# A change to a kernel

A Trainium2 kernel in Tile. Each change is traced through the code before it is run; then its result is given, and at the end why.

## The inputs

From the reference program:

~~~python
D_MODEL = 2048
BATCH = 1
SEQ = 256
DEPTH = 1
HG_HEADS = 16
HG_KDIM = 128
HG_VDIM = 128
HG_WIDTH = HG_HEADS * HG_KDIM
HG_CHUNK = 64
ATTN_GROUPS = ((128, 1), (512, 4), (2048, 16))
ATTN_HEADS_PER_GROUP = 4
HEAD_DIM = 128
ATTN_WIDTH = len(ATTN_GROUPS) * ATTN_HEADS_PER_GROUP * HEAD_DIM
ATTN_OUT = ATTN_HEADS_PER_GROUP * HEAD_DIM
ROPE_THETA = 10000.0
D_FF = 5632
CONV_WIDTH = 3
NORM_EPS = 1e-6
NEG_INF = -1e30
IN_COLS = 4 * HG_WIDTH + 3 * ATTN_WIDTH + 2 * D_MODEL
kernel_name = "hybrid_hgrn2_dilated_attn_convffn"
_drawn_inputs = setup_inputs
def setup_inputs(seed: int = 0) -> dict:
    key = jax.random.key(seed)
    ks = jax.random.split(key, 14)
    nrm = jax.random.normal
    f32 = jnp.float32
    return {
        'x': nrm(ks[0], (BATCH, SEQ, D_MODEL), f32),
        'norm1_g': 1.0 + 0.02 * nrm(ks[1], (DEPTH, D_MODEL), f32),
        'w_in': nrm(ks[2], (DEPTH, D_MODEL, IN_COLS), f32) * D_MODEL ** -0.5,
        'hg_lb_param': 0.5 * nrm(ks[3], (DEPTH + 1, HG_WIDTH), f32),
        'hg_norm_g': 1.0 + 0.02 * nrm(ks[4], (DEPTH, HG_VDIM), f32),
        'w_proj_a': nrm(ks[5], (DEPTH, HG_WIDTH, D_MODEL), f32) * HG_WIDTH ** -0.5,
        'w_proj_b': nrm(ks[6], (DEPTH, ATTN_OUT, D_MODEL), f32) * ATTN_OUT ** -0.5,
        'w_out': nrm(ks[7], (DEPTH, D_MODEL, D_MODEL), f32) * D_MODEL ** -0.5,
        'norm2_g': 1.0 + 0.02 * nrm(ks[8], (DEPTH, D_MODEL), f32),
        'w_up': nrm(ks[9], (DEPTH, D_MODEL, 2 * D_FF), f32) * D_MODEL ** -0.5,
        'conv_w': nrm(ks[10], (DEPTH, CONV_WIDTH, 2 * D_FF), f32) * CONV_WIDTH ** -0.5,
        'conv_b': 0.01 * nrm(ks[11], (DEPTH, 2 * D_FF), f32),
        'w_down': nrm(ks[12], (DEPTH, D_FF, D_MODEL), f32) * D_FF ** -0.5,
        'norm_f_g': 1.0 + 0.02 * nrm(ks[13], (D_MODEL,), f32),
    }
def setup_inputs(seed=0):
    import zlib
    import numpy as np
    out = dict(_drawn_inputs(seed))
    spreads = {}
    factors = {'norm1_g': 4.896,
     'hg_lb_param': 2.831,
     'hg_norm_g': 7.983,
     'norm2_g': 15.652,
     'conv_b': 30.554,
     'norm_f_g': 7.728}
    for name, (base, spread) in spreads.items():
        noise = np.random.default_rng([zlib.crc32(name.encode()), seed]).standard_normal(out[name].shape)
        drawn = base * np.exp(spread * noise) if base else spread * noise
        out[name] = __import__('jax').numpy.asarray(drawn.astype(out[name].dtype))
    for name, factor in factors.items():
        out[name] = (out[name] * factor).astype(out[name].dtype)
    return out
~~~

## The kernel

This version passes the check below. Parts that the changes do not touch are left out, as marked.

~~~python
import math
from collections import deque
from contextlib import ExitStack, contextmanager
import numpy as np
import concourse.bass as bass
import concourse.tile as tile
from concourse import mybir
from concourse._compat import with_exitstack
F32 = mybir.dt.float32
F32R = mybir.dt.float32r
U8 = mybir.dt.uint8
AF = mybir.ActivationFunctionType
ALU = mybir.AluOpType
AX = mybir.AxisListType
P = 128
T = 256
D = 2048
KD = D // P
NJ = D // 512
NH = 16
HG = 4
NGRP = NH // HG
C = HG * T
AG = 3
AH = 4
DFF = 5632
NFF = DFF // P
FB = 4
NBLK = NFF // FB
DOWN = {b: [(j, b - 2 - (b + 1) % 2, b - (b + 1) % 2) for j in ((0, 1) if b % 2 else (2, 3))] for b in range(3, NBLK)}
DOWN[1] = [(0, 0, 1), (1, 0, 1)]
DOWN[2] = [(2, 0, 1), (3, 0, 1)]
DOWN[NBLK - 1] += [(j, NBLK - 2, NBLK - 1) for j in range(NJ)]
UP_PAIRS = "SSPSSPSP"
EPS = 1e-6
UNIT = 16
HIDDEN_WAIT = 2
STAGES = 8
LOOKAHEAD = 2
SIDE_US = 1.8
ALIGN = 8
WARM = 12
START_X = {0: ((2, 4),), 1: ((4, 8),), 2: ((8, 12),), 3: ((12, 16),)}
def up_modes(b):
    return {0: "PPPSSPSP", 1: "SPPSSPSP", 2: "SPPSSPSP"}.get(b, UP_PAIRS)
BOTH = (0, 1)
def up_order(b):
    return {0: (0, 1, 2, 5, 3, 7, 4, 6), 1: (1, 0, 2, 3, 5, 4, 6, 7), 2: (1, 0, 2, 3, 5, 4, 6, 7)}.get(b, tuple(range(KD // 2)))
def stream_spec():
    spec, modes = [], {}
    def stat(name, col, k0, nk):
        for k in range(k0, k0 + nk):
            spec.append((name, k * P, col))
    def mov(name, col, k0, nk):
        for k in range(k0, k0 + nk):
            for c in range(4):
                spec.append((name, k * P, col + c * P))
    def pairs(name, n1, n2, k0, modes_of, order):
        for i in order:
            mode = modes_of[i]
            assert len(spec) % UNIT == 0
            k2, k1 = k0 + 2 * i, k0 + 2 * i + 1
            modes[len(spec) // UNIT] = mode
            blocks = [(k1, n1), (k2, n1), (k2, n2), (k1, n2)] if mode == "S" else [(k1, n1), (k2, n1), (k1, n2), (k2, n2)]
            for k, n in blocks:
                for c in range(4):
                    spec.append((name, k * P, n + c * P))
    o_q, o_f, o_i, o_g = 0, 2048, 4096, 6144
    o_aq, o_ak, o_av, o_ga, o_gb = 8192, 9728, 11264, 12800, 14848
    for k in range(KD):
        for base in (o_av, o_aq):
            for c in range(AH):
                spec.append(("w_in", k * P, base + c * P))
    for h in range(AH):
        stat("w_in", o_ak + h * P, 0, KD)
    for j in range(1, AG):
        for base in (o_aq, o_ak):
            for h in range(AH):
                stat("w_in", base + (j * AH + h) * P, 0, KD)
        mov("w_in", o_av + j * 512, 0, KD)
    for g in range(NGRP):
        for base in (o_f, o_q):
            for h in range(HG):
                stat("w_in", base + (g * HG + h) * P, 0, KD)
        mov("w_in", o_i + g * 512, 0, KD)
        mov("w_in", o_g + g * 512, 0, KD)
    for base in (o_ga, o_gb):
        for j in range(NJ):
            mov("w_in", base + j * 512, 0, KD)
    for j in range(NJ):
        mov("w_proj_b", j * 512, 0, AH)
        mov("w_proj_a", j * 512, 0, KD)
    for j in range(NJ):
        mov("w_out", j * 512, 0, KD)
    for b in range(NBLK):
        pairs("w_up", b * 512, DFF + b * 512, 0, up_modes(b), up_order(b))
        for j, b0, b1 in DOWN.get(b, ()):
            mov("w_down", j * 512, b0 * FB, (b1 - b0) * FB)
    for j in range(NJ):
        mov("w_down", j * 512, (NBLK - 1) * FB, FB)
    assert len(spec) % UNIT == 0
    return spec, modes
NUNITS = len(stream_spec()[0]) // UNIT
MODES = stream_spec()[1]
ADDS = sum(mode == "S" for mode in MODES.values())
ADD_FROM, ADD_SPAN = 44, 120
ORDER = np.concatenate([np.arange(P), np.arange(T - 1, P - 1, -1)])
def block_mask(b):
    p = np.arange(P)[:, None]
    m = np.repeat(np.arange(2), P // 2)[None, :]
    n = np.tile(np.repeat(np.arange(P // (2 * b)), b), 2)[None, :]
    return ((p // (2 * b) == n) & ((p // b) % 2 == m)).astype(np.float32)
LEVELS = (1, 2, 4, 8, 16, 32, 64)
def constants():
    half = P // 2
    inv = np.exp(np.float32(-math.log(10000.0)) * np.arange(half, dtype=np.float32) * np.float32(2.0 / P))
    ang = np.arange(T, dtype=np.float32)[:, None] * inv.astype(np.float32)[None, :]
    cos, sin = np.cos(ang).T, np.sin(ang).T
    rope = np.stack([np.concatenate([cos, cos], 0), np.concatenate([-sin, sin], 0)], 1).astype(np.float32)
    t, s = ORDER[:, None], ORDER[None, :]
    am = []
    for window, dil in ((128, 1), (512, 4), (2048, 16)):
        ok = (t >= s) & ((t - s) % dil == 0) & ((t - s) // dil <= window // dil)
        am.append(np.where(ok, 0.0, -1e30).astype(np.float32))
    levels = [block_mask(b) for b in LEVELS]
    return {
# ... lines 127 to 131 left out
PARAMS = [
    ("g2", KD), ("lb0", NH), ("lb1", NH), ("hn", 1),
    ("cw0", 2 * NFF), ("cw1", 2 * NFF), ("cw2", 2 * NFF), ("cb", 2 * NFF),
]
POFF = {}
# ... lines 137 to 140 left out
NPAR = _o
@with_exitstack
def hybrid_block(ctx, tc, x_p, x_t, weights, g1, gf, params, c_rope, c_mask0, c_mask1, c_level, out):
    nc = tc.nc
    vec, act, pe = nc.vector, nc.scalar, nc.tensor
    const = ctx.enter_context(tc.tile_pool(name="const", bufs=1))
    smp = ctx.enter_context(tc.tile_pool(name="smp", bufs=1))
    align = ctx.enter_context(tc.tile_pool(name="align", bufs=1))
    nc.gpsimd.memset(align.tile([P, ALIGN], F32, name="align"), 0.0)
    wp = ctx.enter_context(tc.tile_pool(name="wp", bufs=1))
    sb = ctx.enter_context(tc.tile_pool(name="sb", bufs=1))
    early = ExitStack()
    sbe = early.enter_context(tc.tile_pool(name="sbe", bufs=1))
    ps8 = ctx.enter_context(tc.tile_pool(name="ps8", bufs=1, space=bass.MemoryType.PSUM))
    turn = [0, 0]
    def w4(shape, name, dt=F32):
        return sb.tile([P] + list(shape), dt, tag="w4", name=name, bufs=18)
    def stage(name):
        return late["stage"].tile([P, 512], F32, tag="o2", name=name, bufs=6 if "pool" in late else STAGES - 2)
    def w1(name, n=T, dt=F32):
        return sbe.tile([P, n], dt, tag="w1", name=name, bufs=8)
    def e4(shape, name):
        return sbe.tile([P] + list(shape), F32, tag="e4", name=name, bufs=4)
    def small(shape, name, tag, bufs=2):
        return smp.tile([P] + list(shape), F32, tag=tag, name=name, bufs=bufs)
    def bank(i, name):
        return ps8.tile([P, 512], F32, tag=f"b{i}", name=name)
    def main_bank(name):
        turn[0] += 1
        return bank((turn[0] - 1) % 4, name)
    def side_bank(name):
        turn[1] += 1
        return bank(4 + (turn[1] - 1) % 4, name)
    g1s = const.tile([P, KD], F32, name="g1s")
    ones = const.tile([P, P], F32, name="ones")
    nc.gpsimd.memset(ones, 1.0)
    eps = const.tile([P, 1], F32, name="eps")
    nc.gpsimd.memset(eps, EPS)
    c15 = const.tile([P, 1], F32, name="c15")
    nc.gpsimd.memset(c15, 1.5)
    par = const.tile([P, NPAR], F32, name="par")
    rope = const.tile([P, 2, T], F32, name="rope")
    ident = const.tile([P, P], F32, name="ident")
    def pc(name, i=0):
        return par[:, POFF[name][0] + i : POFF[name][0] + i + 1]
    raws, splits, late = {}, {}, {}
    dram = ctx.enter_context(tc.tile_pool(name="dram", bufs=1, space=bass.MemoryType.DRAM))
    loaded, ready, to_add = [], {}, deque(sorted(u for u, mode in MODES.items() if mode == "S"))
    def add_blocks():
        if not to_add:
            return
        u = to_add.popleft()
        ready[u] = q = dram.tile([P, 512], F32, tag=f"q1_{u}", name=f"q1_{u}")
        b = [weights[u, :, i * 512 : (i + 1) * 512] for i in range(4)]
        with in_turn(loaded[-1]):
            nc.sync.dma_start(q, b[3])
        nc.gpsimd.dma_start(q, b[0], accum_op=ALU.add)
    ring = [0]
    last = [None, None]
    @contextmanager
    def in_turn(*instructions):
        with ExitStack() as stack:
            for i in instructions:
                stack.enter_context(tc.issue_after(i.ins))
            yield
    act.activation(small([1], "early", "tab", 1), eps, AF.Copy)
    xt = [w4([4, T], f"xt{q}") for q in range(4)]
    def load_x(k0, k1):
        for q in range(k0 // 4, (k1 - 1) // 4 + 1):
            a, b = max(k0, 4 * q), min(k1, 4 * q + 4)
            nc.sync.dma_start(xt[q][:, a - 4 * q : b - 4 * q, :], x_p[:, a:b, :])
    def load(u):
        if u >= NUNITS or u in raws:
            return
        r = wp.tile([P, UNIT * P], F32, tag="raw", name=f"raw{u}", bufs=3)
        n = (4, 2)[u] if u < 2 else 1
        w = UNIT * P // n
        if MODES.get(u) == "S":
            nc.sync.dma_start(r[:, : 3 * 512], weights[u, :, : 3 * 512])
            nc.sync.dma_start(r[:, 3 * 512 :], ready[u])
            n = 0
        for q in range(n):
            l = (nc.sync if u or q else act).dma_start(r[:, q * w : (q + 1) * w], weights[u, :, q * w : (q + 1) * w])
        if n:
            loaded.append(l)
        raws[u] = r
        for k0, k1 in START_X.get(u, ()):
            load_x(k0, k1)
        if u == 3:
            nc.sync.dma_start(ident, c_level[:, len(LEVELS) * P :])
            nc.sync.dma_start(rope, c_rope)
            nc.sync.dma_start(par, params)
    xu = [sbe.tile([P, 2, 2, T], F32R, tag="xu", name=f"xu{i}", bufs=KD // 2) for i in range(KD // 2)]
    def x_pair(k):
        return xu[k // 2][:, k % 2].rearrange("p a t -> p (a t)")
    def split_x(k):
        src, dst, g = xt[k // 4][:, k % 4], xu[k // 2][:, k % 2], g1s[:, k : k + 1]
        act.activation(dst[:, 0], src, AF.Copy, scale=g)
        vec.scalar_tensor_tensor(dst[:, 1], src, g, dst[:, 0].bitcast(F32), op0=ALU.mult, op1=ALU.subtract)
    def two_parts(hi, lo, src):
        act.activation(hi, src, AF.Copy)
        vec.tensor_tensor(lo, src, hi.bitcast(F32), op=ALU.subtract)
    def pair_tile(name):
        more = late.get("pool")
        n = ring[0] % (6 if more else 4)
        ring[0] = (n + 1) if more else (n + 1) % 4
        pool, bufs = (wp, 4) if n < 4 else (more, 2)
        return pool.tile([P, 2, 1024], F32R, tag="pair", name=name, bufs=bufs)
    def split_s(u):
        r = raws[u].rearrange("p (b n) -> p b n", b=4)
        pool = late["pool"]
        def parts(name, src):
            t = pair_tile(name)
            hi, lo = t[:, 0].rearrange("p (b n) -> p b n", b=2), t[:, 1].rearrange("p (b n) -> p b n", b=2)
            two_parts(hi, lo, src)
            return [(hi[:, i], lo[:, i]) for i in range(2)]
        b11, b21 = parts(f"sa{u}", r[:, 0:2])
        q2 = pool.tile([P, 512], F32, tag="q", name=f"q{u}", bufs=1)
        vec.tensor_tensor(q2, r[:, 2], r[:, 3], op=ALU.add)
        b22, q1 = parts(f"se{u}", r[:, 2:4])
        vec.tensor_tensor(r[:, 0], q2, r[:, 0], op=ALU.subtract)
        vec.tensor_tensor(r[:, 1], q2, r[:, 1], op=ALU.add)
        q3, q4 = parts(f"sf{u}", r[:, 0:2])
        g = pool.tile([P, 2, 512], F32R, tag="sg", name=f"sg{u}", bufs=1)
        two_parts(g[:, 0], g[:, 1], q2)
        splits[u] = {"11": b11, "21": b21, "22": b22, "q3": q3, "q1": q1, "q4": q4, "q2": (g[:, 0], g[:, 1])}
    def split(u):
        if u >= NUNITS or u in splits:
            return
        load(u)
        if MODES.get(u) == "S":
            split_s(u)
            return
        parts = []
        half = UNIT * P // 2
        for s in range(2):
            if u == NUNITS - NJ:
                hi, lo = w4([half], f"hi{u}_{s}", F32R), w4([half], f"lo{u}_{s}", F32R)
            else:
                t = pair_tile(f"hl{u}_{s}")
                hi, lo = t[:, 0], t[:, 1]
            n = 2 if u == 0 else 1
            w = half // n
            for q in range(n):
                raw = raws[u][:, s * half + q * w : s * half + (q + 1) * w]
                if u < KD // 2 and q == 0:
                    split_x(2 * u + s)
                last[0] = act.activation(hi[:, q * w : (q + 1) * w], raw, AF.Copy)
                last[1] = vec.tensor_tensor(lo[:, q * w : (q + 1) * w], raw, hi[:, q * w : (q + 1) * w].bitcast(F32), op=ALU.subtract)
            parts.append((hi, lo))
        splits[u] = parts
    ones_r = const.tile([P, P], F32R, name="ones_r")
    vec.tensor_copy(ones_r, ones)
    warm = side_bank("warm")
    for _ in range(WARM):
        pe.matmul(warm[:, :P], ones, ones, start=True, stop=True)
    pos = [0]
    side = deque()
    debt = [0.0]
    def pump(us):
        debt[0] += us
        while side and debt[0] > 0:
            try:
                debt[0] -= next(side[0])
            except StopIteration:
                side.popleft()
        if not side:
            debt[0] = min(debt[0], 0.0)
    def drain():
        while side:
            for _ in side[0]:
                pass
            side.popleft()
        debt[0] = 0.0
    def begin_unit(u):
        for v in range(u, u + LOOKAHEAD + 1):
            split(v)
        load(u + LOOKAHEAD + 1)
        pump(SIDE_US)
        if u >= ADD_FROM and (u - ADD_FROM) * ADDS // ADD_SPAN < ADDS:
            while len(to_add) > ADDS - 1 - (u - ADD_FROM) * ADDS // ADD_SPAN:
                add_blocks()
    def next_pair():
        u = pos[0] // UNIT
        begin_unit(u)
        pos[0] += UNIT
        if MODES[u] == "S":
            return splits[u]
        (h0, l0), (h1, l1) = splits[u]
        return {
            n: (h[:, i * 512 : (i + 1) * 512], l[:, i * 512 : (i + 1) * 512])
            for n, h, l, i in (("11", h0, l0, 0), ("21", h0, l0, 1), ("12", h1, l1, 0), ("22", h1, l1, 1))
        }
    def next_tiles(n):
        i = pos[0]
        u, r = divmod(i, UNIT)
        if r == 0:
            begin_unit(u)
        h, q = divmod(r, UNIT // 2)
        hi, lo = splits[u][h]
        pos[0] += n
        return hi[:, q * P : (q + n) * P], lo[:, q * P : (q + n) * P]
    def tile_step(ps, pairs, k, nk):
        hi, lo = next_tiles(1)
        pair = pairs(k)
        pe.matmul(ps, hi, pair, start=(k == 0), stop=False, skip_group_check=True)
        pe.matmul(ps[:, T:], lo, pair[:, :T], start=False, stop=(k == nk - 1), skip_group_check=True)
    def stationary(pairs, nk, name):
        ps = main_bank(name)
        for k in range(nk):
            tile_step(ps, pairs, k, nk)
        return ps
    def summed(ps, dst, name):
        t = w1(name)
        act.activation(t, ps[:, T:], AF.Copy)
        vec.tensor_tensor(dst, ps[:, :T], t, op=ALU.add)
    def split_pair(dst, src):
        act.activation(dst[:, 0], src, AF.Copy)
        vec.tensor_tensor(dst[:, 1], src, dst[:, 0].bitcast(F32), op=ALU.subtract)
    def newton_rsqrt(r, v, s):
        act.activation(s, v, AF.Sqrt)
        vec.reciprocal(r, s)
        vec.tensor_tensor(s, r, r, op=ALU.mult)
        vec.scalar_tensor_tensor(s, v, -0.5, s, op0=ALU.mult, op1=ALU.mult)
        vec.scalar_tensor_tensor(r, s, 1.5, r, op0=ALU.add, op1=ALU.mult)
    def rsqrt_rows(ssq, n, r, name):
        ps = side_bank(f"{name}_ps")
        pe.matmul(ps[:, :T], ones, ssq, start=True, stop=True)
        v = w1(f"{name}_v")
        vec.tensor_scalar(v, ps[:, :T], 1.0 / n, EPS, op0=ALU.mult, op1=ALU.add)
        newton_rsqrt(r, v, w1(f"{name}_s"))
    ssq = w1("ssq1")
    rst = const.tile([P, 2], F32, name="rst")
    rstd = const.tile([P, T], F32, name="rstd1")
    def first_norm():
        for q in range(4):
            sq = w4([4, T], f"sq{q}")
            act.activation(sq, xt[q], AF.Square)
            r = w1("ssqp", T) if q else ssq
            vec.tensor_reduce(r, sq.rearrange("p k t -> p t k"), axis=AX.X, op=ALU.add)
            if q:
                vec.tensor_tensor(ssq, ssq, r, op=ALU.add)
            yield 1.7
        rsqrt_rows(ssq, D, rstd, "rstd1")
# ... lines 385 to 390 left out
        for m in range(2):
            vec.tensor_copy(rst[:, m : m + 1], ps[:, m * P : m * P + 1])
        with in_turn(*last):
            lower_bounds()
        yield 2.0
    lbm = const.tile([P, NH], F32, name="lbm")
    lbe = const.tile([P, 2, NH], F32, name="lbe")
    lb = const.tile([P, 2, NH], F32, name="lb")
    def lower_bounds():
        l0 = par[:, POFF["lb0"][0] : POFF["lb0"][0] + NH]
        l1 = par[:, POFF["lb1"][0] : POFF["lb1"][0] + NH]
        vec.tensor_tensor(lbm, l0, l1, op=ALU.max)
        vec.tensor_tensor(lbe[:, 0], l0, lbm, op=ALU.subtract)
        vec.tensor_tensor(lbe[:, 1], l1, lbm, op=ALU.subtract)
        act.activation(lbe, lbe, AF.Exp)
        vec.tensor_tensor(lbm, lbe[:, 0], lbe[:, 1], op=ALU.add)
        vec.reciprocal(lbm, lbm)
        vec.tensor_tensor(lb[:, 0], lbe[:, 0], lbm, op=ALU.mult)
        vec.tensor_scalar(lb[:, 1], lb[:, 0], -1.0, 1.0, op0=ALU.mult, op1=ALU.add)
    side.append(first_norm())
    def moving_step(pst, parts, k, k0, nk):
        hi, lo = next_tiles(4)
        for m in range(2):
            xh, xl = parts(k, m)
            pe.matmul(pst[m], xl, hi, start=(k == k0), stop=False)
            pe.matmul(pst[m], xh, hi, start=False, stop=False)
            pe.matmul(pst[m], xh, lo, start=False, stop=(k == k0 + nk - 1))
    def moving(parts, k0, nk, name, pst=None):
        pst = pst or [main_bank(f"{name}_{m}") for m in range(2)]
        for k in range(k0, k0 + nk):
            moving_step(pst, parts, k, k0, nk)
        return pst
    PRODUCTS = {
        "S": ((1, "a11", "11"), (2, "a12", "21"), (5, "x1", "q1"), (3, "x4", "22"), (7, "x3", "q3"), (4, "a22", "q4"), (6, "x2", "q2")),
        "P": (
            (2, "a11", "11"), (2, "a12", "21"), (4, "a21", "11"), (4, "a22", "21"),
            (5, "a21", "12"), (5, "a22", "22"), (3, "d1", "12"), (3, "d2", "22"),
        ),
    }
    def operands(a, mode, i, name):
        f = a.rearrange("p k m t -> p (k m) t")
        if mode == "S":
            x = stage(f"{name}x32_{i}").rearrange("p (b t) -> p b t", b=4)
            vec.tensor_tensor(x[:, 0:2], f[:, 3:4].to_broadcast([P, 2, P]), f[:, 1:3], op=ALU.subtract)
            vec.tensor_tensor(x[:, 2], f[:, 2], x[:, 0], op=ALU.subtract)
            vec.tensor_tensor(x[:, 3], f[:, 0], x[:, 2], op=ALU.subtract)
            own = late["hv"].tile([P, 2, 3, P], F32R, tag=f"{name}s", name=f"{name}s{i}", bufs=sum(m == "S" for m in UP_PAIRS))
            parts = own, w4([2, 4, P], f"{name}x{i}", F32R)
            two_parts(parts[0][:, 0], parts[0][:, 1], f[:, 0:3])
            two_parts(parts[1][:, 0], parts[1][:, 1], x)
            names = ("a12", "a22", "a11"), ("x1", "x3", "x2", "x4")
            if i in BOTH:
                d = stage(f"{name}d32_{i}")[:, : 3 * P].rearrange("p (k t) -> p k t", k=3)
                vec.tensor_tensor(d[:, :2], a[:, :, 0], a[:, :, 1], op=ALU.subtract)
                vec.tensor_copy(d[:, 2], f[:, 3])
                parts += (w4([2, 3, P], f"{name}b{i}", F32R),)
                two_parts(parts[2][:, 0], parts[2][:, 1], d)
                names += (("d2", "d1", "a21"),)
        else:
            d = stage(f"{name}d32_{i}")[:, :T].rearrange("p (k t) -> p k t", k=2)
            vec.tensor_tensor(d, a[:, :, 0], a[:, :, 1], op=ALU.subtract)
            parts = w4([2, 4, P], f"{name}a{i}", F32R), late["hv"].tile([P, 2, 2, P], F32R, tag=f"{name}d", name=f"{name}d{i}", bufs=sum(m != "S" for m in UP_PAIRS))
            two_parts(parts[0][:, 0], parts[0][:, 1], f)
            two_parts(parts[1][:, 0], parts[1][:, 1], d)
            names = ("a12", "a22", "a11", "a21"), ("d2", "d1")
        return {n: (t[:, 0, j], t[:, 1, j]) for t, ns in zip(parts, names) for j, n in enumerate(ns)}
    def sevenfold(ops, modes_of, order, name):
        sums = {i: late_bank(i, f"{name}_{i}") for i in range(1, 8)}
        left = {i: sum(p[0] == i for mode in modes_of for p in PRODUCTS[mode]) for i in sums}
        fresh = set(sums)
        for i in order:
# ... lines 462 to 470 left out
    def unfold(p, r, neg, name):
        r0, r1 = r[:, 0:1], r[:, 1:2]
        t, v = stage(f"{name}t"), stage(f"{name}v")
        act.activation(t, p[1], AF.Copy)
        vec.tensor_tensor(v, p[6], t, op=ALU.subtract)
        c11, c21, c12, c22 = (
            late["stage"].tile([P, 512], F32, tag="c", name=f"{name}c{n}", bufs=4) for n in ("11", "21", "12", "22")
# ... lines 478 to 480 left out
        act.activation(c12, v, AF.Copy, scale=r0)
        vec.scalar_tensor_tensor(c21, p[7], neg, c21, op0=ALU.mult, op1=ALU.add)
        vec.scalar_tensor_tensor(c11, p[2], r0, c11, op0=ALU.mult, op1=ALU.add)
        vec.scalar_tensor_tensor(c22, p[5], r1, c21, op0=ALU.mult, op1=ALU.subtract)
        vec.scalar_tensor_tensor(c12, p[5], r0, c12, op0=ALU.mult, op1=ALU.add)
        vec.scalar_tensor_tensor(c21, p[4], r1, c21, op0=ALU.mult, op1=ALU.add)
        vec.scalar_tensor_tensor(c12, p[3], r0, c12, op0=ALU.mult, op1=ALU.add)
        return c11, c21, c12, c22
    def x_parts(k, m):
        pair = x_pair(k)
        return pair[:, m * P : (m + 1) * P], pair[:, T + m * P : T + (m + 1) * P]
    def normed(pst, dst):
        for m in range(2):
            act.activation(dst[:, m], pst[m], AF.Copy, scale=rst[:, m : m + 1])
    def sig(pst, dst):
        for m in range(2):
            act.activation(dst[:, m], pst[m], AF.Sigmoid, scale=rst[:, m : m + 1])
    aq, ak, av = [], [], []
    def rope_side(raw, dst, name):
        xs = w4([AH, T], f"xs_{name}")
        nc.gpsimd.dma_start(xs[0:64], raw[64:128])
        nc.gpsimd.dma_start(xs[64:128], raw[0:64])
        cosr = rope[:, 0:1].to_broadcast([P, AH, T])
        sinr = rope[:, 1:2].to_broadcast([P, AH, T])
        vec.tensor_tensor(dst, raw, cosr, op=ALU.mult)
        yield 1.2
        vec.tensor_tensor(xs, xs, sinr, op=ALU.mult)
        yield 1.2
        vec.tensor_tensor(dst, dst, xs, op=ALU.add)
        yield 1.2
    def attention_in(j, nm, banks=None):
        raw = w4([AH, T], f"a{nm}raw{j}")
        for h in range(AH):
            ps = banks[h] if banks else stationary(x_pair, KD, f"a{nm}{j}_{h}")
            summed(ps, raw[:, h], f"a{nm}t{j}_{h}")
        dst = w4([AH, T], f"a{nm}{j}")
        side.append(rope_side(raw, dst, f"{nm}{j}"))
        return dst
    v0 = w4([2, 512], "av0")
    vps = [main_bank(f"avp0_{m}") for m in range(2)]
    qps = [(main_bank if h < 2 else side_bank)(f"aqp0_{h}") for h in range(AH)]
    with tc.manual_schedule(engines={mybir.EngineType.Activation, mybir.EngineType.DVE, mybir.EngineType.SP}):
        nc.sync.dma_start(g1s, g1)
        load_x(0, 2)
        for k in range(KD):
            moving_step(vps, x_parts, k, 0, KD)
            for h in range(AH):
                tile_step(qps[h], x_pair, k, KD)
        drain()
    normed(vps, v0)
    aq.append(attention_in(0, "q", qps))
    ak.append(attention_in(0, "k"))
    av.append(v0)
    for j in range(1, AG):
        aq.append(attention_in(j, "q"))
        ak.append(attention_in(j, "k"))
        v = w4([2, 512], f"av{j}")
        normed(moving(x_parts, 0, KD, f"avp{j}"), v)
        av.append(v)
    mask0, mask1 = w4([AG, P], "mask0"), w4([AG, T], "mask1")
    nc.gpsimd.dma_start(mask0, c_mask0)
    nc.gpsimd.dma_start(mask1, c_mask1)
    ob = [w4([2, 2, T], f"ob{i}", F32R) for i in range(2)]
    scale = float(P) ** -0.5
    def attention_side():
        for h in range(AH):
            pts = []
            for m in range(2):
                w = P * (m + 1)
                sm = w4([AG * w], f"sm{h}_{m}")
                banks = [(0, 3)] if m == 0 else [(0, 2), (2, 3)]
                for lo_j, hi_j in banks:
                    ps = side_bank(f"sc{h}_{m}_{lo_j}")
# ... lines 554 to 595 left out
    NL = len(LEVELS)
# ... lines 597 to 604 left out
    def pick(t, offset, *dims):
        a = t[:]
        return bass.AP(tensor=a.tensor, offset=a.offset + offset, ap=[list(a.ap[0])] + [list(d) for d in dims])
    M = HG * P
    def earlier(t, b):
        return pick(t, 0, (M + b, 2), (2 * b, M // (2 * b)), (1, b))
    def later(t, b):
        return pick(t, b, (M - b, 2), (2 * b, M // (2 * b)), (1, b))
    def hgrn_side(g, f, k, q, gt, v):
        qp = w4([2, HG, P], f"qp{g}")
        vec.tensor_tensor(qp, q, k, op=ALU.mult)
# ... lines 616 to 629 left out
        vec.tensor_tensor(qp, q, f, op=ALU.mult)
        yield 1.2
        tot, nt = f, 2 * M
        for li, b in enumerate(LEVELS):
            ps = side_bank(f"lv{g}_{b}")
            psv = ps.rearrange("p (m h t) -> p m h t", m=2, h=HG)
            ks = sbe.tile([P, M], F32, tag="o2", name=f"ks{g}_{b}", bufs=5)
# ... lines 637 to 658 left out
            if b < 64:
                new = sbe.tile([P, half], F32, tag=f"tot{b}", name=f"tot{g}_{b}", bufs=1)
# ... lines 661 to 666 left out
        a01 = sbe.tile([P, HG, P], F32, tag="a01", name=f"a01_{g}", bufs=1)
        act.activation(a01.rearrange("p h t -> p (h t)"), ps, AF.Copy)
        yield 0.1
        for m in range(2):
# ... lines 671 to 676 left out
            sq = sbe.tile([P, M], F32, tag="o2", name=f"osq{g}_{m}", bufs=5)
# ... lines 678 to 684 left out
            o1 = sbe.tile([P, HG, P], F32, tag="o2", name=f"oo{g}_{m}", bufs=5)
# ... lines 686 to 701 left out
    def halves(a):
        return a.rearrange("p (m t) -> p m t", m=2)
# ... lines 704 to 717 left out
        vec.tensor_tensor(t, t, r, op=ALU.mult)
        return t
    def silu(t, name):
        s = w4(list(t.shape[1:]), name)
        act.activation(s, t, AF.Sigmoid)
        vec.tensor_tensor(t, t, s, op=ALU.mult)
# ... lines 724 to 737 left out
        pst = moving(x_parts, 0, KD, f"gp{g}")
# ... lines 739 to 743 left out
    for n in range(2):
        for j in range(NJ):
            t = w4([2, 512], f"eg{n}_{j}")
            sig(moving(x_parts, 0, KD, f"egp{n}_{j}"), t)
            eg.append(t)
    drain()
    early.close()
    late["hv"] = ctx.enter_context(tc.tile_pool(name="sbh", bufs=1))
    mid = ExitStack()
    sbm = mid.enter_context(tc.tile_pool(name="sbm", bufs=1))
    late["stage"] = sbm
    def ob_parts(k, m):
        pair = ob[k // 2][:, k % 2].rearrange("p a t -> p (a t)")
        return pair[:, m * P : (m + 1) * P], pair[:, T + m * P : T + (m + 1) * P]
    def ot_parts(k, m):
        og = ot[k // HG, m]
        return og[:, k % HG, 0], og[:, k % HG, 1]
    mixed = [[sbm.tile([P, 4, 2, P], F32R, tag="mix", name=f"mix{j}_{m}", bufs=2 * NJ) for m in range(2)] for j in range(NJ)]
    def mix_parts(k, m):
        t = mixed[k // 4][m]
        return t[:, k % 4, 0], t[:, k % 4, 1]
    for j in range(NJ):
        psb = moving(ob_parts, 0, AH, f"yb{j}")
        ybs = []
        for m in range(2):
            yb = stage(f"ybs{j}_{m}")
            vec.tensor_tensor(yb, psb[m], eg[NJ + j][:, m], op=ALU.mult)
            ybs.append(yb)
        psa = moving(ot_parts, 0, KD, f"ya{j}")
        for m in range(2):
            ya = stage(f"yas{j}_{m}")
            vec.tensor_tensor(ya, psa[m], eg[j][:, m], op=ALU.mult)
            vec.tensor_tensor(ya, ya, ybs[m], op=ALU.add)
            pt = side_bank(f"mixt{j}_{m}")
            for c in range(4):
                pe.transpose(pt[:, c * P : (c + 1) * P], ya[:, c * P : (c + 1) * P], ident)
            pt = pt.rearrange("p (c t) -> p c t", c=4)
            hi, lo = (
                pick(mixed[j][m], a * P + (P - 1 if m else 0), (2 * P, 4), (-1 if m else 1, P)) for a in range(2)
            )
            act.activation(hi, pt, AF.Copy)
            vec.tensor_tensor(lo, pt, hi.bitcast(F32), op=ALU.subtract)
    ht = []
    for j in range(NJ):
        t = w4([2, 512], f"h{j}")
        act.dma_start(t, x_t[:, j])
        ht.append(t)
    hv = []
    def square_sums(name):
        return const.tile([P, 2, NJ], F32, name=name)
    def square_sum(dst, j, m, name):
        act.activation(stage(name), ht[j][:, m], AF.Square, accum_out=dst[:, m, j : j + 1])
    def rsqrt_tokens(sums, name):
        v, r, s = (const.tile([P, 2], F32, name=f"{name}_{n}") for n in "vrs")
        vec.tensor_reduce(v, sums, axis=AX.X, op=ALU.add)
        vec.tensor_scalar(v, v, 1.0 / D, EPS, op0=ALU.mult, op1=ALU.add)
        newton_rsqrt(r, v, s)
        return r, s
    ss2 = square_sums("ss2")
    for j in range(NJ):
        pst = moving(mix_parts, 0, KD, f"wo{j}")
        h = ht[j]
        for m in range(2):
            vec.tensor_tensor(h[:, m], h[:, m], pst[m], op=ALU.add)
        for i in range(2):
            pt = side_bank(f"ht{j}_{i}").rearrange("p (c t) -> p c t", c=2)
            for c in range(2):
                for m in range(2):
                    n = (2 * i + c) * P
                    pe.transpose(pt[:, c, m * P : (m + 1) * P], h[:, m, n : n + P], ident)
            a = stage(f"hg{j}_{i}").rearrange("p (c t) -> p c t", c=2)
            for c in range(2):
                act.activation(a[:, c], pt[:, c], AF.Copy, scale=pc("g2", 4 * j + 2 * i + c))
            hv.append(operands(a.rearrange("p c (m t) -> p c m t", m=2), UP_PAIRS[len(hv)], len(hv), "hv"))
        for m in range(2):
            square_sum(ss2, j, m, f"sq2_{j}_{m}")
# ... lines 820 to 823 left out
    place = {2: 0, 4: 1, 5: 2, 3: 3, 1: 4, 7: 5, 6: 6, 8: 7}
    def late_bank(i, name):
        return bank(place[i], name)
    late["pool"] = late["stage"] = ctx.enter_context(tc.tile_pool(name="sbl", bufs=1))
    def convolve(ups, c0, t, name):
        for i in range(2):
            pt = late_bank(8, f"{name}t{i}").rearrange("p (c t) -> p c t", c=2)
            for c in range(2):
                for m in range(2):
                    n = (2 * i + c) * P
                    pe.transpose(pt[:, c, m * P : (m + 1) * P], ups[m][:, n : n + P], ident)
            taps = [stage(f"{name}e{n}{i}").rearrange("p (c t) -> p c t", c=2) for n in range(2)]
            d = t[:, 2 * i : 2 * i + 2]
            for c in range(2):
# ... lines 838 to 841 left out
            for n, e in enumerate(taps):
                vec.tensor_tensor(d[:, :, 2 - n :], d[:, :, 2 - n :], e[:, :, : T - 2 + n], op=ALU.add)
            yield SIDE_US
    ff = {}
    def hidden_side(b, sums):
        c11, c21, c12, c22 = unfold(sums, rstd2, neg2, f"up{b}")
        for _ in range(HIDDEN_WAIT):
            yield SIDE_US
        a, g = (late["pool"].tile([P, FB, T], F32, tag="uc", name=f"u{n}{b}", bufs=2) for n in "ab")
        yield from convolve((c11, c21), b * FB, a, f"ua{b}")
        gelu = act.activation(a, a, AF.Gelu_apprx_tanh)
        if b == NBLK - 1:
            with in_turn(gelu):
                act.activation(small([1], "tab", "tab", 1), eps, AF.Sqrt)
        yield from convolve((c12, c22), NFF + b * FB, g, f"ub{b}")
        vec.tensor_tensor(g, a, g, op=ALU.mult)
        ff[b] = [w4([2, 2, T], f"ff{b}_{i}", F32R) for i in range(2)]
        for i in range(2):
            d, s = ff[b][i], g[:, 2 * i : 2 * i + 2]
            two_parts(d[:, :, 0], d[:, :, 1], s)
    def ff_parts(k, m):
        t = ff[k // FB][k % FB // 2][:, k % 2]
        return t[:, 0, m * P : (m + 1) * P], t[:, 1, m * P : (m + 1) * P]
    for b in range(NBLK):
        sums = sevenfold(hv, up_modes(b), up_order(b), f"up{b}")
        drain()
        side.append(hidden_side(b, sums))
        pump(0.0001)
        for j, b0, b1 in DOWN.get(b, ()):
            pst = moving(ff_parts, b0 * FB, (b1 - b0) * FB, f"dn{b}_{j}", [late_bank(i, f"dn{b}_{j}_{i}") for i in ((4, 6) if j % 2 else (1, 5))])
            for m in range(2):
                if b == NBLK - 1:
                    vec.tensor_tensor(ht[j][:, m], ht[j][:, m], pst[m], op=ALU.add)
                else:
                    t = stage(f"dns{b}_{j}_{m}")
                    act.activation(t, pst[m], AF.Copy)
                    nc.gpsimd.dma_start(ht[j][:, m], t, accum_op=ALU.add)
    drain()
    gfb = [w4([2, 512], f"gfb{i}") for i in range(2)]
    for i in range(2):
        nc.gpsimd.dma_start(gfb[i].rearrange("p a n -> p (a n)"), gf[:, i * 1024 : (i + 1) * 1024].to_broadcast([P, 1024]))
    ss3 = square_sums("ss3")
    v3, r3, s3 = (const.tile([P, 2], F32, name=f"rstd3_{n}") for n in "vrs")
    first = NUNITS - NJ
    for m in range(2):
        mc = slice(m, m + 1)
        for j in range(NJ):
            if not m:
                begin_unit(first + j)
            ps = late_bank((7, 6, 8, 2)[j] if m else (1, 5, 4, 3)[j], f"last{m}_{j}")
            for k in range(FB):
                xh, xl = ff_parts((NBLK - 1) * FB + k, m)
                hi, lo = (t[:, k % 2 * 512 : (k % 2 + 1) * 512] for t in splits[first + j][k // 2])
                pe.matmul(ps, xl, hi, start=(k == 0), stop=False)
                pe.matmul(ps, xh, hi, start=False, stop=False)
                pe.matmul(ps, xh, lo, start=False, stop=(k == FB - 1))
            h = ht[j][:, m]
            vec.tensor_tensor(h, h, ps, op=ALU.add)
            square_sum(ss3, j, m, f"sq3_{j}_{m}")
            if j < NJ - 1:
                vec.tensor_tensor(h, h, gfb[j // 2][:, j % 2], op=ALU.mult)
        v, r, t = v3[:, mc], r3[:, mc], s3[:, mc]
        vec.tensor_reduce(v, ss3[:, m], axis=AX.X, op=ALU.add)
        vec.tensor_scalar(v, v, 1.0 / D, EPS, op0=ALU.mult, op1=ALU.add)
        newton_rsqrt(r, v, t)
        for j in range(NJ):
# ... lines 908 to 910 left out
            elif j == 1:
                act.activation(h, h, AF.Copy, scale=r)
            else:
                vec.tensor_scalar(h, h, r, None, op0=ALU.mult)
            (act if j % 2 else nc.sync).dma_start(out[:, j, m], h)
def kernel(**inputs):
    import concourse.bacc as _bacc
    from concourse.bass_utils import run_bass_kernel_spmd as _run
    a = {k: np.asarray(v) for k, v in inputs.items()}
    mats = {n: a[n][0] for n in ("w_in", "w_proj_a", "w_proj_b", "w_out", "w_up", "w_down")}
    spec, _ = stream_spec()
# ... lines 922 to 924 left out
    def cols(v):
        return np.asarray(v).reshape(-1, P).T
    par = np.empty((P, NPAR), np.float32)
    values = {
        "g2": cols(a["norm2_g"][0]),
        "lb0": cols(a["hg_lb_param"][0]), "lb1": cols(a["hg_lb_param"][1]), "hn": cols(a["hg_norm_g"][0]),
        "cw0": cols(a["conv_w"][0, 0]), "cw1": cols(a["conv_w"][0, 1]), "cw2": cols(a["conv_w"][0, 2]),
        "cb": cols(a["conv_b"][0]),
    }
    for n, (o, wd) in POFF.items():
        par[:, o : o + wd] = values[n]
    def tokens_last(x):
        return np.ascontiguousarray(x.T.reshape(KD, P, T).transpose(1, 0, 2))
    arrays = {
        "x_p": tokens_last(a["x"][0][ORDER]),
        "x_t": np.ascontiguousarray(a["x"][0].reshape(2, P, NJ, 512).transpose(1, 2, 0, 3)),
        "weights": w.reshape(NUNITS, P, UNIT * P),
        "g1": cols(a["norm1_g"][0]),
        "gf": np.ascontiguousarray(a["norm_f_g"][None]),
# ... lines 944 to 947 left out
    args = [nc.dram_tensor(n, v.shape, mybir.dt.from_np(v.dtype), kind="ExternalInput").ap() for n, v in arrays.items()]
    args.append(nc.dram_tensor("y", (P, NJ, 2, 512), F32, kind="ExternalOutput").ap())
    with tile.TileContext(nc) as tc:
        hybrid_block(tc, *args)
    r = _run(nc, [arrays], core_ids=[0])
# ... lines 953 to 955 left out
~~~

## The check

Each version is built for the chip and then run in the instruction-level simulator with its race detector on. The run must end, and the outputs must be finite and agree with the reference within bounds. A version can fail by a data race, a semaphore race, a deadlock, NaN or inf, wrong values, a read of memory that it has not written, or a refusal by the build. The simulator fills memory that was never written with NaN and refuses most reads of bytes that still belong to an earlier tile. Tile gives a tile its slot at its first write; tiles of one tag take their slots in the order in which the code first writes them, while other ready work may be reordered; a deadlock over slots is found when the kernel is built.

## Change 1, to the kernel above

~~~diff
--- before.py
+++ after.py
@@ -31,7 +31,7 @@
 DOWN[1] = [(0, 0, 1), (1, 0, 1)]
 DOWN[2] = [(2, 0, 1), (3, 0, 1)]
 DOWN[NBLK - 1] += [(j, NBLK - 2, NBLK - 1) for j in range(NJ)]
-UP_PAIRS = "SSPSSPSP"
+UP_PAIRS = "SSSPSSSP"
 EPS = 1e-6
 UNIT = 16
 HIDDEN_WAIT = 2
@@ -42,10 +42,10 @@
 WARM = 12
 START_X = {0: ((2, 4),), 1: ((4, 8),), 2: ((8, 12),), 3: ((12, 16),)}
 def up_modes(b):
-    return {0: "PPPSSPSP", 1: "SPPSSPSP", 2: "SPPSSPSP"}.get(b, UP_PAIRS)
+    return "PPSPSSSP" if b < 3 else UP_PAIRS
 BOTH = (0, 1)
 def up_order(b):
-    return {0: (0, 1, 2, 5, 3, 7, 4, 6), 1: (1, 0, 2, 3, 5, 4, 6, 7), 2: (1, 0, 2, 3, 5, 4, 6, 7)}.get(b, tuple(range(KD // 2)))
+    return {0: (0, 1, 3, 2, 4, 5, 7, 6), 1: (0, 2, 1, 4, 3, 5, 6, 7), 2: (0, 2, 1, 4, 3, 5, 6, 7)}.get(b, tuple(range(KD // 2)))
 def stream_spec():
     spec, modes = [], {}
     def stat(name, col, k0, nk):
@@ -102,8 +102,13 @@
     return spec, modes
 NUNITS = len(stream_spec()[0]) // UNIT
 MODES = stream_spec()[1]
-ADDS = sum(mode == "S" for mode in MODES.values())
-ADD_FROM, ADD_SPAN = 44, 120
+DRAM_SUMS = sorted(u for u, mode in MODES.items() if mode == "S")
+ADD_FROM, ADD_TO, ADD_LATE = 44, 166, 8
+def additions(u):
+    n = len(DRAM_SUMS) + 2
+    if u <= ADD_TO:
+        return max(0, (u - ADD_FROM) * (n - 12) // (ADD_TO - ADD_FROM))
+    return min(n, n - 12 + (u - ADD_TO) // ADD_LATE)
 ORDER = np.concatenate([np.arange(P), np.arange(T - 1, P - 1, -1)])
 def block_mask(b):
     p = np.arange(P)[:, None]
@@ -156,7 +161,7 @@
     def w4(shape, name, dt=F32):
         return sb.tile([P] + list(shape), dt, tag="w4", name=name, bufs=18)
     def stage(name):
-        return late["stage"].tile([P, 512], F32, tag="o2", name=name, bufs=6 if "pool" in late else STAGES - 2)
+        return late["stage"].tile([P, 512], F32, tag="o2", name=name, bufs=5 if "pool" in late else STAGES - 2)
     def w1(name, n=T, dt=F32):
         return sbe.tile([P, n], dt, tag="w1", name=name, bufs=8)
     def e4(shape, name):
@@ -183,19 +188,21 @@
     ident = const.tile([P, P], F32, name="ident")
     def pc(name, i=0):
         return par[:, POFF[name][0] + i : POFF[name][0] + i + 1]
-    raws, splits, late = {}, {}, {}
+    raws, splits, loaded_q, late = {}, {}, {}, {}
     dram = ctx.enter_context(tc.tile_pool(name="dram", bufs=1, space=bass.MemoryType.DRAM))
-    loaded, ready, to_add = [], {}, deque(sorted(u for u, mode in MODES.items() if mode == "S"))
+    loaded, ready, to_add, to_copy = [], {}, deque(DRAM_SUMS), deque()
     def add_blocks():
-        if not to_add:
-            return
-        u = to_add.popleft()
-        ready[u] = q = dram.tile([P, 512], F32, tag=f"q1_{u}", name=f"q1_{u}")
-        b = [weights[u, :, i * 512 : (i + 1) * 512] for i in range(4)]
-        with in_turn(loaded[-1]):
-            nc.sync.dma_start(q, b[3])
-        nc.gpsimd.dma_start(q, b[0], accum_op=ALU.add)
-    ring = [0]
+        turns = [to_copy.popleft()] if len(to_copy) > (2 if to_add else 0) else []
+        if to_add:
+            u = to_add.popleft()
+            ready[u] = [dram.tile([P, 512], F32, tag=f"q{i}_{u}", name=f"q{i}_{u}") for i in (1, 2)]
+            turns.append((u, ready[u][0], weights[u, :, 3 * 512 :], 0))
+            to_copy.append((u, ready[u][1], ready[u][0], 2))
+        for u, q, src, i in turns:
+            with in_turn(loaded[-1]):
+                nc.sync.dma_start(q, src)
+            nc.gpsimd.dma_start(q, weights[u, :, i * 512 : (i + 1) * 512], accum_op=ALU.add)
+    ring, added = [0], [0]
     last = [None, None]
     @contextmanager
     def in_turn(*instructions):
@@ -215,9 +222,11 @@
         r = wp.tile([P, UNIT * P], F32, tag="raw", name=f"raw{u}", bufs=3)
         n = (4, 2)[u] if u < 2 else 1
         w = UNIT * P // n
-        if MODES.get(u) == "S":
+        if u in DRAM_SUMS:
             nc.sync.dma_start(r[:, : 3 * 512], weights[u, :, : 3 * 512])
-            nc.sync.dma_start(r[:, 3 * 512 :], ready[u])
+            nc.sync.dma_start(r[:, 3 * 512 :], ready[u][0])
+            loaded_q[u] = late["pool"].tile([P, 512], F32, tag="q", name=f"q{u}", bufs=2)
+            nc.sync.dma_start(loaded_q[u], ready[u][1])
             n = 0
         for q in range(n):
             l = (nc.sync if u or q else act).dma_start(r[:, q * w : (q + 1) * w], weights[u, :, q * w : (q + 1) * w])
@@ -254,15 +263,14 @@
             hi, lo = t[:, 0].rearrange("p (b n) -> p b n", b=2), t[:, 1].rearrange("p (b n) -> p b n", b=2)
             two_parts(hi, lo, src)
             return [(hi[:, i], lo[:, i]) for i in range(2)]
+        q2 = loaded_q[u]
+        g = pool.tile([P, 2, 512], F32R, tag="sg", name=f"sg{u}", bufs=1)
+        two_parts(g[:, 0], g[:, 1], q2)
         b11, b21 = parts(f"sa{u}", r[:, 0:2])
-        q2 = pool.tile([P, 512], F32, tag="q", name=f"q{u}", bufs=1)
-        vec.tensor_tensor(q2, r[:, 2], r[:, 3], op=ALU.add)
         b22, q1 = parts(f"se{u}", r[:, 2:4])
         vec.tensor_tensor(r[:, 0], q2, r[:, 0], op=ALU.subtract)
         vec.tensor_tensor(r[:, 1], q2, r[:, 1], op=ALU.add)
         q3, q4 = parts(f"sf{u}", r[:, 0:2])
-        g = pool.tile([P, 2, 512], F32R, tag="sg", name=f"sg{u}", bufs=1)
-        two_parts(g[:, 0], g[:, 1], q2)
         splits[u] = {"11": b11, "21": b21, "22": b22, "q3": q3, "q1": q1, "q4": q4, "q2": (g[:, 0], g[:, 1])}
     def split(u):
         if u >= NUNITS or u in splits:
@@ -317,9 +325,9 @@
             split(v)
         load(u + LOOKAHEAD + 1)
         pump(SIDE_US)
-        if u >= ADD_FROM and (u - ADD_FROM) * ADDS // ADD_SPAN < ADDS:
-            while len(to_add) > ADDS - 1 - (u - ADD_FROM) * ADDS // ADD_SPAN:
-                add_blocks()
+        while added[0] < additions(u):
+            add_blocks()
+            added[0] += 1
     def next_pair():
         u = pos[0] // UNIT
         begin_unit(u)
@@ -421,7 +429,7 @@
             moving_step(pst, parts, k, k0, nk)
         return pst
     PRODUCTS = {
-        "S": ((1, "a11", "11"), (2, "a12", "21"), (5, "x1", "q1"), (3, "x4", "22"), (7, "x3", "q3"), (4, "a22", "q4"), (6, "x2", "q2")),
+        "S": ((6, "x2", "q2"), (1, "a11", "11"), (2, "a12", "21"), (5, "x1", "q1"), (3, "x4", "22"), (7, "x3", "q3"), (4, "a22", "q4")),
         "P": (
             (2, "a11", "11"), (2, "a12", "21"), (4, "a21", "11"), (4, "a22", "21"),
             (5, "a21", "12"), (5, "a22", "22"), (3, "d1", "12"), (3, "d2", "22"),
@@ -868,7 +876,7 @@
         side.append(hidden_side(b, sums))
         pump(0.0001)
         for j, b0, b1 in DOWN.get(b, ()):
-            pst = moving(ff_parts, b0 * FB, (b1 - b0) * FB, f"dn{b}_{j}", [late_bank(i, f"dn{b}_{j}_{i}") for i in ((4, 6) if j % 2 else (1, 5))])
+            pst = moving(ff_parts, b0 * FB, (b1 - b0) * FB, f"dn{b}_{j}", [late_bank(i, f"dn{b}_{j}_{i}") for i in ((4, 7) if j % 2 else (1, 5))])
             for m in range(2):
                 if b == NBLK - 1:
                     vec.tensor_tensor(ht[j][:, m], ht[j][:, m], pst[m], op=ALU.add)
~~~

### Trace

1. Hunks in the diff's order:
   - `UP_PAIRS` becomes "SSSPSSSP", with S at 0, 1, 2, 4, 5, 6.
   - `up_modes(b)` for b < 3 becomes "PPSPSSSP", and `up_order` changes.
   - `ADDS` gives way to `DRAM_SUMS`, `additions(u)`, `ADD_TO` and `ADD_LATE`.
   - Late `stage` slots go from 6 to 5.
   - `add_blocks` makes two DRAM tiles per S unit. The second is filled from a delayed queue, `to_copy`.
   - `load` reads both DRAM tiles. Tag "q" gets 2 slots and is DMA-filled.
   - `split_s` takes q2 from `loaded_q` and writes tag "sg" before the pair tiles.
   - `begin_unit` calls `add_blocks` until `added[0]` reaches `additions(u)`.
   - The product on bank 6 comes first in "S".
   - Odd-j down sums use sums 4 and 7.

2. Operand names. Units in P mode need a11, a12, a21, a22, d1 and d2. In blocks 0 to 2, indices 0 and 1 are P while `operands` prepares them as "S". `if i in BOTH:` with `BOTH = (0, 1)` adds "d2", "d1" and "a21" for exactly those two. Index 2 is S everywhere, and 3 and 7 are P everywhere. Both orders are permutations of 0 to 7. Names are complete.

3. Unit numbers. `w_in` takes 8 + 4 + 24 + 64 + 32 = 132 units, the projections 20 and `w_out` 16, so the up blocks start at 168. Block 0 is 168–175. Block 1 is 176–183 with down units 184 and 185. Block 2 is 186–193 with 194 and 195. Block 3 starts at 196, and each later block starts 12 units on: 208, 220, 232, 244, 256, 268, 280. Block 10 has 8 down units to 295 and four last units follow, so NUNITS is 300. S units per block are 4, 4, 4 and then 6 in each of eight blocks, 60 in all. The first are 171, 172, 173, 175 and the last are 280, 281, 282, 284, 285, 286.

4. Does the first S load find its tiles? `load(171)` runs in `begin_unit(168)`, ahead of that call's additions. `n = len(DRAM_SUMS) + 2` is 62. `additions(166)` is 122 * 50 // 122 = 50, and `additions(167)` is 50. So 50 calls have been made and `ready[171]` exists. `late["pool"]` is set before the first `sevenfold`, so the "q" tile has a pool. The early reads are covered if the copies have caught up, which depends on the queue.

5. `add_blocks` by hand. The condition `len(to_copy) > (2 if to_add else 0)` is evaluated before the append.
   - Call 1: length 0, no pop, append gives 1.
   - Call 2: length 1, no pop, append gives 2.
   - Call 3: length 2 is not above 2, no pop, append gives 3.
   - Call 4: length 3, pop the first unit's second sum, append, length 3 again.
   - Call 50: 47 second sums issued, 3 queued.
   - Call 60: `to_add` still holds one entry at the test, so one is popped and one appended. 57 are issued and 3 queued.
   - Call 61: `to_add` is empty, the limit is 0, one pop: 58 issued.
   - Call 62: one pop: 59 issued, one queued.

6. Does a 63rd call occur? `while added[0] < additions(u)` is the only printed caller, and `min(n, n - 12 + (u - ADD_TO) // ADD_LATE)` is capped at 62. That is reached at u = 262 (50 + 96 // 8), and stays there to the end. The lag is three calls while n allows two extra. The entry left in `to_copy` is the last appended, that of unit 286.

7. Does anything else write `ready[286][1]`? The tile is created in call 60. The only writers of a second sum are `nc.sync.dma_start(q, src)` and the accumulating gpsimd DMA over `turns`, both needing the missing pop. The first tile, `ready[286][0]`, is written in call 60. The second has its own tag, `q2_286`, and no writer.

8. Is it read? `begin_unit(283)` reaches `load(286)`. 286 is in `DRAM_SUMS`, so `nc.sync.dma_start(loaded_q[u], ready[u][1])` reads 128 × 512 floats of a DRAM tile with no first write. `split_s(286)` then uses q2 in `two_parts` and in q3 and q4. The read is unconditional on every schedule.

9. Timing of the other 59. S index i needs i + 3 calls. Index 48 (unit 262) loads at `begin_unit(259)`, after 61 calls, against 51 needed. Index 59 (unit 285) needs 62, reached long before. Each copy of q1 into q2 is traced after q1's accumulation, and tile dependencies order the DMAs through completion waits, as the Trainium skill's DMA page requires of a DMA reading an earlier one's output. Only unit 286 is short.

10. Slot cycles from "sg" with one slot. `begin_unit(195)` traces `split(197)`, whose "sg" write waits for unit 196's q2 matmuls. That product is now first and uses sum 6, which `unfold` of block 2 released in trace order before the down units. Those now use sums 4, 7, 1 and 5, so the q2 product does not wait for the down copies. "q" for 173 needs 171's slot, whose readers were traced in `begin_unit(169)`. No cycle appears.

11. Banks and stage slots. `place` maps 4 to bank 1 and 7 to bank 5, distinct from sums 1 and 5 (banks 4 and 2). The taps and copies shown hold two or three stage tiles at a time against 5 slots. The body of `sevenfold` and part of `unfold` are left out.

12. Space. "q" adds 2 KiB, late stage drops 2 KiB, "hvs" adds 3 KiB and "hvd" drops 2 KiB, net 1 KiB. The w4 operand count stays 10 (6 + 2 + 2 against 5 + 2 + 3). The total cannot be formed from printed lines.

13. Values. q1 = b3 + b0 and q2 = q1 + b2 match the old `r[:, 2] + r[:, 3]`. In `split_s`, q2 is read before and after the in-place writes to `r[:, 0]` and `r[:, 1]` and is not altered itself.

14. Weighing. The space growth is small, and the tight "sg" slot is closed by the product order. The certain fault is the off-by-one in the queue: 62 calls issue 59 second sums, and unit 286 loads a tile nothing wrote. The forecast is a read of never-written memory. NaN downstream or a refusal at the build would be secondary forms of the same missing write.

Verdict before the run: it reads memory that it has not written, or goes out of bounds (chance of passing: 3 in 100).

### Result

The version produced NaN or inf.

~~~text
NonfiniteError: q2_286_11672 has 65536 nan elements, 100%
~~~

## Trying a fix

Steps 6 to 8 found this fault: q2_286 is the DRAM tile `ready[286][1]`, and the 65536 nan elements, 100%, are its 128 × 512 floats. A repair has to supply call 63; raising the count in `additions` keeps the delay of `to_copy`.

~~~diff
--- before.py
+++ after.py
@@ -106,5 +106,5 @@
 ADD_FROM, ADD_TO, ADD_LATE = 44, 166, 8
 def additions(u):
-    n = len(DRAM_SUMS) + 2
+    n = len(DRAM_SUMS) + 3
     if u <= ADD_TO:
         return max(0, (u - ADD_FROM) * (n - 12) // (ADD_TO - ADD_FROM))
~~~

The cap becomes 63, reached at unit 262. Calls 61, 62 and 63 empty `to_copy`, so unit 286 has its second sum before `begin_unit(283)` loads it. Before the up blocks 51 calls are made instead of 50, and no space is added. The remaining risks are a slightly shifted DMA order and a fault in the last units that the NaN hid; both look small. Chance of passing: 92 in 100.

The patched version passed the check.

The run confirms that the extra call removes the fault; the patched version was not run on a chip. The patch cures the fault: the bytes of the last second sum are now produced before they are loaded. It adds no wait beyond those of the added DMAs and gives up no part of the change. A repair does not have to supply call 63, as the text before the run says: by the code, lowering the 2 in the test on `to_copy` to 1 would issue the last second sum in call 62 (not run). No hunk was tested alone.

## Why change 1 failed

The rule that decides comes from the code: a three-call lag against two extra calls leaves one queued entry without its DMAs. That this shows as NaN comes from the stated fill of memory never written.

By the code a chip would be harmed too: it would use stale DRAM contents for q2, q3 and q4 of that unit (not run). The original kernel computed q2 from `r[:, 2]` and `r[:, 3]` on VectorE, so it had no such queue.

The trace in hindsight. The forecast was right about the cause: steps 5 to 8 decided it. The check showed it as NaN in that tile, which step 14 ranked only as a secondary form.

Step 9 is false in three places. "S index i needs i + 3 calls": it is i + 4, as index 0 is popped in call 4. "Index 48 (unit 262)": unit 262 is index 47, needing 51, and index 48 is unit 268. "Index 59 (unit 285)": unit 285 is index 58, needing 62; index 59 is unit 286 and needs 63. Step 13 says that q2 is read after the in-place writes to `r[:, 0]` and `r[:, 1]`; in the changed `split_s` it is read before them in `two_parts` and then by the two writes themselves, and not after them. The values are as step 13 says.

Steps 10 and 11 rest partly on the left-out body of `sevenfold`, and step 11 also on `unfold`. The pass of the patched version settles the slot, bank and space doubts for the check only. No second fault showed.

To carry over. When work is issued through a delayed queue under a fixed call budget, run the first and last calls by hand, noting whether the length is tested before the append, and confirm that the last queued entry is popped before its tile is read.
